# Hybrid block: bidirectional gated scan, gated convolution, adaptive normalisation

A Trainium2 kernel in Tile, and a series of changes to it. Each change is traced through the code, then its result is given.

The kernel normalises the tokens, transposes them into columns and splits activations and weight slabs into high and low float32r parts, so that each projection is three matmuls per k step. For every head, `b1_dense` (for head 0, `first`) projects keys and values of the context and of the second half, and `b1_scan` runs the backward states and stores what the second half needs in DRAM. Each half then runs the convolution branch, the heads' scans, the gating slabs and `output`. The work is written as Python generators that `inter` and `mix` interleave, which fixes the order in which the code issues instructions. Tile derives the semaphores from that order and hands each tag's slots from tile to tile as their last accessors finish.

## The inputs

The reference program's inputs, by name, type and shape:

~~~text
x: float32 [1, 2048, 1024]
c: float32 [1, 1024]
ctx: float32 [1, 256, 1024]
c_ctx: float32 [1024]
w_ada: float32 [1, 1024, 3072]
b_ada: float32 [1, 3072]
g_norm: float32 [1, 1024]
w_in: float32 [1, 1024, 11296]
b_in: float32 [1, 11296]
w_conv: float32 [1, 3, 1024]
b_conv: float32 [1, 1024]
g_head: float32 [1, 1024]
w_pa: float32 [1, 1024, 1024]
w_pb: float32 [1, 1024, 1024]
w_out: float32 [1, 1024, 1024]
b_out: float32 [1, 1024]
g_final: float32 [1024]
~~~

## The kernel

This version passes the check below. Parts that the changes do not touch are left out, as marked.

~~~python
from contextlib import ExitStack
import concourse.bass as bass
import concourse.tile as tile
from concourse import mybir
from concourse.masks import make_identity
from concourse._compat import with_exitstack
F32 = mybir.dt.float32
FR = mybir.dt.float32r
BF = mybir.dt.bfloat16
AF = mybir.ActivationFunctionType
OP = mybir.AluOpType
PSUM = bass.MemoryType.PSUM
DRAM = bass.MemoryType.DRAM
P = 128
D = 1024
NK = 8
L = 2048
T = 1024
NC = T // P
LC = 256
NH = 8
EPS = 1e-6
QS = 128.0 ** -0.5
BIG = 1e30
C_Q, C_K, C_V, C_G = 0, 1024, 2048, 3072
C_O, C_ZB, C_BA, C_CA, C_XA, C_ZA, C_GA, C_GB = [3104 + 1024 * i for i in range(8)]
class _Part:
    def __init__(self, owner, part):
        self.owner, self.part = owner, part
    def __getitem__(self, k):
        return self.owner.tile(k, self.part)
@with_exitstack
def hybrid_kernel(ctx: ExitStack, tc, x, c, ctxt, c_ctx, w_ada, b_ada, g_norm, w_in, b_in,
# ... lines 34 to 41 left out
    cp = ctx.enter_context(tc.tile_pool(name="cp", bufs=1))
    rp = ctx.enter_context(tc.tile_pool(name="rp", bufs=1))
    wp = ctx.enter_context(tc.tile_pool(name="wp", bufs=2))
    tp = ctx.enter_context(tc.tile_pool(name="tp", bufs=2))
    pd = ctx.enter_context(tc.tile_pool(name="pd", bufs=3, space=PSUM))
    pm = ctx.enter_context(tc.tile_pool(name="pm", bufs=1, space=PSUM))
    dp = ctx.enter_context(tc.tile_pool(name="dp", bufs=1, space=DRAM))
# ... lines 49 to 52 left out
    def nm(s):
        uid[0] += 1
        return f"{s}_{uid[0]}"
    def reg(r, i, shape, dt=F32):
        return rp.tile(shape, dt, tag=f"r{r}_{i}", name=nm(f"r{r}_{i}"))
    def r3():
        return rp.tile([P, 8, T], F32, tag="big", name=nm("big"))
    def t2k(shape=None, dt=F32):
        return tp.tile(shape or [P, 512], dt, tag="t2k", name=nm("t2k"), bufs=3)
    def dense_ps():
        return pd.tile([P, 512], F32, tag="pd", name=nm("pd"))
    def small_ps(shape=None):
        return pm.tile(shape or [P, 512], F32, tag="pa", name=nm("pa"), bufs=2)
    ld = nc.sync
    def drain(g):
        for _ in g:
            pass
    def gap(n):
        for _ in range(n):
            yield
    def chain(*gs):
        for g in gs:
            yield from g
    def inter(bg, fg, ratio):
        acc = 0.0
        for _ in fg:
            acc += ratio
            while acc >= 1.0:
                acc -= 1.0
                next(bg, None)
    def mix(bg, fg, ratio):
        inter(bg, fg, ratio)
        drain(bg)
    bi = b_in[0]
    vec0 = tp.tile([16, P], F32, tag="hf", name="vec0", bufs=1)
    for r0, src in ((0, c[0]), (8, c_ctx)):
        ld.dma_start(vec0[r0:r0 + 8, :], src.rearrange("(r q) -> r q", q=P))
    ident = cp.tile([P, P], F32, name="ident")
    make_identity(nc, ident)
    ones = cp.tile([P, P], F32, name="ones")
    nc.gpsimd.memset(ones, 1.0)
    zero = cp.tile([P, 16], F32, name="zero")
    nc.gpsimd.memset(zero, 0.0)
    neghalf = cp.tile([P, 16], F32, name="neghalf")
    nc.gpsimd.memset(neghalf, -0.5)
    tri = []
    for d in range(2):
        t = cp.tile([P, P], F32, name=f"tri{d}")
        s = 1 if d == 0 else -1
        nc.gpsimd.affine_select(t, ones, pattern=[[s, P]], base=0, channel_multiplier=-s,
                                compare_op=OP.is_ge, fill=0.0)
        tri.append(t)
    sel = cp.tile([64, 32], F32, name="sel")
    nc.vector.tensor_tensor(sel, ident[0:64, 0:32], ident[0:64, 32:64], op=OP.add)
    vec1 = t2k([P, P])
    nc.gpsimd.memset(vec1, 0.0)
    for r0, n, src in [(88, 8, g_norm[0]), (0, 24, bi[0:3072]), (24, 64, bi[3104:11296])]:
        nc.gpsimd.dma_start(vec1[r0:r0 + n, :], src.rearrange("(r q) -> r q", q=P))
    vec2 = t2k([P, P])
    nc.gpsimd.memset(vec2, 0.0)
    rows2 = [(0, 24, b_ada[0]), (24, 8, b_conv[0]), (32, 8, w_conv[0, 0]), (40, 8, w_conv[0, 1]),
             (48, 8, w_conv[0, 2]), (56, 8, g_head[0])]
    for r0, n, src in rows2:
        nc.gpsimd.dma_start(vec2[r0:r0 + n, :], src.rearrange("(r q) -> r q", q=P))
    gbias = cp.tile([P, 32], F32, name="gbias")
    nc.gpsimd.dma_start(gbias, bass.AP(tensor=bi.tensor, offset=bi.offset + C_G, ap=[[0, P], [1, 32]]))
    pv = small_ps()
    nc.tensor.transpose(pv[:, 0:16], vec0, ident[0:16, 0:16])
    sc_t = cp.tile([P, 16], F32, name="sc_t")
    sc = cp.tile([P, 16], F32, name="sc")
    nc.scalar.activation(sc_t, pv[:, 0:16], AF.Tanh, scale=0.5)
    nc.vector.scalar_tensor_tensor(sc, sc_t, 1.0, pv[:, 0:16], op0=OP.add, op1=OP.mult)
    nc.vector.tensor_scalar(sc, sc, 0.5, None, op0=OP.mult)
    def split(hi, lo, raw):
        nc.scalar.copy(hi, raw)
        nc.vector.tensor_tensor(lo, raw, hi.bitcast(F32), op=OP.subtract)
    scv = sc.rearrange("p (s k) -> p k s", s=2)
    strip = []
    for i in range(2):
        st = reg(0, 12 + i, [P, 4, 140], FR)
        nc.vector.tensor_copy(st.rearrange("p k (a b) -> p k a b", b=14),
                              zero[:, None, None, 0:14].to_broadcast([P, 4, 10, 14]))
        split(st[:, :, 12:14], st[:, :, 14:16], scv[:, 4 * i:4 * i + 4])
        strip.append(st)
    shift = cp.tile([P, 8, 2], F32, name="shift")
    gsc = cp.tile([P, 8, 2], F32, name="gsc")
    pada = small_ps()
    for q in range(2):
        for k in range(NK):
# ... lines 142 to 145 left out
            wl = reg(0, 2 * (i % 6) + 1, [P, 1024], FR)
            split(wh, wl, wt)
            for j in range(2):
                o = 12 - 4 * (2 * q + j)
                for pi, ww in enumerate((wh, wl)):
                    nc.tensor.matmul(pada, strip[k // 4][:, k % 4, o:o + P], ww[:, j * 512:(j + 1) * 512],
                                     start=(i + j + pi == 0), stop=(i == 15 and j + pi == 2))
        if q == 0:
            pv = small_ps()
            nc.tensor.transpose(pv[:, 0:P], vec1, ident)
            cols1 = cp.tile([P, 96], F32, name="cols1")
            nc.vector.tensor_copy(cols1, pv[:, 0:96])
            nc.tensor.transpose(pv[:, P:2 * P], vec2, ident)
            cols2 = cp.tile([P, 64], F32, name="cols2")
# ... lines 160 to 173 left out
    hcols = cp.tile([P, 88], F32, name="hcols")
    nc.vector.tensor_scalar(hcols, cols1[:, 0:88], 0.5, None, op0=OP.mult)
    qcols = cp.tile([P, 8], F32, name="qcols")
    nc.vector.tensor_scalar(qcols, cols1[:, 0:8], QS, None, op0=OP.mult)
    ghq = cp.tile([P, 8], F32, name="ghq")
    nc.vector.tensor_scalar(ghq, cols2[:, 56:64], 0.25, None, op0=OP.mult)
    def bcol(col):
        j = col // P if col < C_G else 24 + (col - C_O) // P
        return cols1[:, j:j + 1]
    def hcol(col):
        j = col // P if col < C_G else 24 + (col - C_O) // P
        return hcols[:, j:j + 1]
    hxd = dp.tile([NK, P, T], F32, name="hxd")
    hxsd = dp.tile([2, NK, P, T], F32, name="hxsd")
    def rstd(dst, ss, n):
        w = dst.shape[1]
        nc.gpsimd.tensor_scalar(dst, ss, 1.0 / n, EPS, op0=OP.mult, op1=OP.add)
        nc.gpsimd.tensor_tensor(dst, dst, neghalf[:, 0:w], op=OP.pow)
    def norm(src, xt, i, eng):
        xi = xt[i]
        ld.dma_start(xi, src[i * P:(i + 1) * P, :])
        rs = tp.tile([P, 1], F32, tag="rs", name=nm("rs"), bufs=4)
        ss = tp.tile([P, 2], F32, tag="ss", name=nm("ss"), bufs=4)
        for j in range(2):
            junk = pm.tile([P, 512], F32, tag="pu", name=nm("junk"))
            nc.scalar.activation(junk, xi[:, S2[j]], AF.Square, accum_out=ss[:, j:j + 1])
        nc.gpsimd.tensor_tensor(rs, ss[:, 0:1], ss[:, 1:2], op=OP.add)
        rstd(rs, rs, D)
        if eng is nc.scalar:
            nc.scalar.activation(xi, xi, AF.Copy, scale=rs)
        else:
            eng.tensor_scalar(xi, xi, rs, None, op0=OP.mult)
    def cols(xt, i0, nt, s, dest, spill, bank, lo_eng=None):
        w = nt * P
        for k in range(NK):
            pt = bank(k)
            for i in range(nt):
                nc.tensor.transpose(pt[:, i * P:(i + 1) * P], xt[i0 + i][:, k * P:(k + 1) * P], ident)
                if spill is not None:
                    yield
            val = t2k()
            nc.vector.tensor_scalar(val[:, 0:w], pt[:, 0:w], gsc[:, k, s:s + 1], shift[:, k, s:s + 1],
                                    op0=OP.mult, op1=OP.add)
            if dest is not None:
                hi, lo = dest(k)
                nc.scalar.activation(hi, pt[:, 0:w], AF.Identity, bias=shift[:, k, s:s + 1], scale=gsc[:, k, s:s + 1])
                lo_eng(k).tensor_tensor(lo, val[:, 0:w], hi.bitcast(F32), op=OP.subtract)
                yield
            if spill is not None:
                ld.dma_start(hxd[k, :, spill:spill + w], val[:, 0:w])
    SPL = 2
    def load_slab(src, col):
        wr = wp.tile([P, NK, P], F32, tag="wr", name=nm("wr"))
        ld.dma_start(wr, src.rearrange("(k p) n -> p k n", p=P)[:, :, col:col + P])
        wh = wp.tile([P, NK, P], FR, tag="wh", name=nm("wh"))
        wl = wp.tile([P, NK, P], FR, tag="wl", name=nm("wl"))
        for i in range(SPL):
            ks = slice(i * NK // SPL, (i + 1) * NK // SPL)
            split(wh[:, ks], wl[:, ks], wr[:, ks])
        return wh, wl
    def dense(w, xs, widths, evac, by_k=False):
        wh, wl = w
        xh, xl = xs
        cols = [(j, n, sum(widths[:j])) for j, n in enumerate(widths)]
        for grp in ([cols] if by_k else [[c_] for c_ in cols]):
            pss = [dense_ps() for _ in grp]
            for k in range(NK):
                for pi, (ww, xx) in enumerate(((wh, xh), (wh, xl), (wl, xh))):
                    for ps, (j, n, o) in zip(pss, grp):
                        nc.tensor.matmul(ps[:, 0:n], ww[:, k, :], xx[k][:, o:o + n],
                                         start=(k == 0 and pi == 0), stop=(k == NK - 1 and pi == 2))
                        if n == 512 or (3 * k + pi) % 2:
                            yield
            for ps, (j, n, o) in zip(pss, grp):
                evac(j, ps[:, 0:n], slice(o, o + n))
    def proj(src, col, xs, evac, by_k=False):
        yield from dense(load_slab(src, col), xs, W2, evac, by_k)
    def proj2(src, cs, xs, evacs):
        ws = [load_slab(src, col) for col in cs]
        pss = [[dense_ps() for _ in S2], [pm.tile([P, 512], F32, tag="pn", name=nm("pd2"), bufs=2) for _ in S2]]
        for k0, k1 in ((0, 5), (5, NK)):
            parts = [[(k, i) for k in range(k0, k1)] for i in range(2)]
            parts = [[p for ps in zip(*parts) for p in ps]] if k0 == 0 else parts
            for part in parts:
                for k, i in part:
                    for pi, (ww, xx) in enumerate(((ws[i][0], xs[0]), (ws[i][0], xs[1]), (ws[i][1], xs[0]))):
                        for ps, s in zip(pss[i], S2):
                            nc.tensor.matmul(ps, ww[:, k, :], xx[k][:, s],
                                             start=(k == 0 and pi == 0), stop=(k == NK - 1 and pi == 2))
                            yield
                if k1 == NK:
                    i = part[0][1]
                    for j, s in enumerate(S2):
                        evacs[i](j, pss[i][j], s)
    gt = {}
    GAPS = [8, 24, 9, 22, 36, 14]
    mwd = [dp.tile([2, 2, 64, P], F32, name=f"mwd{i}") for i in range(2)]
    def load_gate_w(R):
        g32 = reg(R, 8, [P, NK, 32])
        ld.dma_start(g32, w_in.rearrange("(k p) n -> p k n", p=P)[:, :, C_G:C_G + 32])
        gw = reg(R, 15, [P, NK, P], FR)
        for b in range(4):
            nc.vector.tensor_copy(gw[:, :, 64 + 16 * b:80 + 16 * b], zero[:, None, :].to_broadcast([P, NK, 16]))
        split(gw[:, :, 0:32], gw[:, :, 32:64], g32)
        return gw
    def gates(key, gw, xs, widths, nch):
        n = 8 * nch
        pg = small_ps()
        o = 0
        for w in widths:
            ps = dense_ps()
            for k in range(NK):
                for pi, xx in enumerate(xs):
                    nc.tensor.matmul(ps[:, 0:w], gw[:, k, :], xx[k][:, o:o + w],
                                     start=(k == 0 and pi == 0), stop=(k == NK - 1 and pi == 1))
            g64 = t2k([64, 512])
            nc.scalar.copy(g64[:, 0:w], ps[0:64, 0:w])
            yield from gap(GAPS[0])
            for q in range(w // P):
                ch = o // P + q
# ... lines 294 to 297 left out
        ig = tp.tile([P, 2, 8, nch], F32, tag="gtmp", name=nm("ig"), bufs=3)
        fg = tp.tile([P, 2, 8, nch], F32, tag="gtmp", name=nm("fg"), bufs=3)
        for d in range(2):
            for t, dst in ((0, ig), (1, fg)):
                b0 = d * 16 + t * 8
                nc.vector.tensor_tensor(dst[:, d], pgv[:, d, t], gbias[:, b0:b0 + 8, None].to_broadcast([P, 8, nch]),
                                        op=OP.add)
        e = tp.tile([P, 2, 8, nch], F32, tag="gtmp", name=nm("e"), bufs=3)
# ... lines 306 to 309 left out
        nc.vector.scalar_tensor_tensor(fl, fl, 0.0, el, op0=OP.min, op1=OP.subtract)
        yield from gap(GAPS[1])
        res = []
        for d in range(2):
# ... lines 314 to 317 left out
            bb = tp.tile([P, 2, n], F32, tag="bb", name=nm("bb"), bufs=3)
            nc.scalar.copy(bb.rearrange("p a n -> p (a n)"), pb[:, 0:2 * n])
            a = cp.tile([P, n], F32, name=nm("a"))
            nc.vector.tensor_tensor(a, ig[:, d].rearrange("p h c -> p (h c)"), bb[:, 0, :], op=OP.subtract)
# ... lines 322 to 324 left out
        for d in range(2):
            pt = small_ps()
            nc.tensor.transpose(pt[0:n, 0:P], res[d]["a"], ident)
            ar = tp.tile([64, P], F32, tag="ar", name=nm("ar"), bufs=1)
            nc.scalar.copy(ar[0:n, :], pt[0:n, 0:P])
            cm = tp.tile([64, P], F32, tag="cm", name=nm("cm"), bufs=3)
# ... lines 331 to 337 left out
        for d in range(2):
# ... lines 339 to 342 left out
            amb = tp.tile([P, n], F32, tag="amb", name=nm("amb"), bufs=3)
# ... lines 344 to 348 left out
    for d in range(2):
        t = cp.tile([P, 8], F32, name=f"mcarry{d}")
        nc.vector.memset(t, 0.0)
        mcarry.append(t)
    def gate_finish(key, d, half):
        g = gt[key][d]
        n, nch = g["n"], g["nch"]
        mp = tp.tile([P, 8, nch], F32, tag="gtmp", name=nm("mp"), bufs=3)
        ml = tp.tile([P, 8, nch], F32, tag="gtmp", name=nm("ml"), bufs=3)
# ... lines 358 to 367 left out
        dec = cp.tile([P, n], F32, name=nm("dec"))
        nc.vector.tensor_tensor(dec, mpf, mlf, op=OP.subtract)
        nc.scalar.activation(dec, dec, AF.Exp)
        wk = cp.tile([P, n], F32, name=nm("wk"))
# ... lines 372 to 374 left out
        if half is None:
            return
        yield from gap(GAPS[4])
        pt = small_ps()
        nc.tensor.transpose(pt[0:n, 0:P], mpf, ident)
        mpc = tp.tile([64, 1], F32, tag="mpc", name=nm("mpc"))
# ... lines 381 to 383 left out
        wr = tp.tile([64, P], F32, tag="ar", name=nm("wr"), bufs=1)
        nc.scalar.activation(wr, mr, AF.Exp, bias=mpc, scale=-1.0)
        ld.dma_start(mwd[half][0, d], mr)
        ld.dma_start(mwd[half][1, d], wr)
        yield from gap(GAPS[5])
        pt = small_ps()
        nc.tensor.transpose(pt[:, 0:n], mr, ident[0:n, 0:n])
        em = cp.tile([P, n], F32, name=nm("em"))
# ... lines 392 to 395 left out
    ktd = dp.tile([NH, P, T], F32, name="ktd")
    ktokd = dp.tile([NH, P, NC, P], F32, name="ktokd")
    vtokd = dp.tile([NH, P, NC, 129], F32, name="vtokd")
    cbd = dp.tile([NH, P, NC, 129], F32, name="cbd")
    std = [dp.tile([NH, P, 129], F32, name=f"std{d}") for d in range(2)]
    def tok_tiles(src, dst, c0, m):
        pt = small_ps()
        for i in range(m):
            nc.tensor.transpose(pt[:, i * P:(i + 1) * P], src[:, (c0 + i) * P:(c0 + i + 1) * P], ident)
            yield
        nc.scalar.copy(dst[:, c0:c0 + m, 0:P], pt[:, 0:m * P].rearrange("p (c d) -> p c d", d=P))
    def update(new, old, ktok, vtok, wk, dec, tag="pu"):
        vw = tp.tile([P, 129], F32, tag="vw", name=nm("vw"))
        nc.gpsimd.tensor_scalar(vw, vtok, wk, None, op0=OP.mult)
        pu = pm.tile([P, 129], F32, tag=tag, name=nm(tag), bufs=1 if tag == "pu" else 2)
        nc.tensor.matmul(pu, ktok, vw, start=True, stop=True)
        if old is None:
            nc.vector.tensor_copy(new, pu)
        else:
            nc.vector.scalar_tensor_tensor(new, old, dec, pu, op0=OP.mult, op1=OP.add)
    def cstate():
        return tp.tile([P, 129], F32, tag="cst", name=nm("cst"), bufs=3)
    def bwd_step(g, h, ch, ktok, vtok, cb, new=None, tag="pu"):
        j = h * NC + ch
        update(cb[:, ch - 1, :] if new is None else new, cb[:, ch, :], ktok[:, ch, :], vtok[:, ch, :],
               g["wk"][:, j:j + 1], g["dec"][:, j:j + 1], tag)
    def to_sb(dst, col, eng=None):
        def evac(j, ps, s):
            nc.scalar.activation(dst[:, s], ps, AF.Identity, bias=bcol(col))
        return evac
    def b1_dense(h, R, hx, hc, res):
        cx = cxs[:, h % 2]
        for i, (col, tag) in enumerate(((C_K + h * P, 2 + h % 2), (C_V + h * P, (6, 13)[h % 2]))):
            w = load_slab(w_in, col)
            yield from dense(w, hc, (LC,), to_sb(cx[:, i, :], col))
            t = reg(R, tag, [P, T])
            yield from dense(w, hx, W2, to_sb(t, col), h == NH - 1 and i == 1)
            res.append(t)
        res.append(cx)
    def b1_scan(h, R, res):
        kT, vT, cx = res
        tkc = reg(R, 14, [P, 2, 2, 129])
        ktc, vtc = tkc[:, 0, :, 0:P], tkc[:, 1]
        ktok = reg(R, 7 + h % 2, [P, NC, P])
        vtok = reg(R, 9 + h % 2, [P, NC, 129])
        cb = reg(R, 11, [P, NC, 129])
        ld.dma_start(ktd[h], kT)
        nc.gpsimd.memset(vtc[:, :, P:P + 1], 1.0)
        nc.gpsimd.memset(vtok[:, :, P:P + 1], 1.0)
        yield from tok_tiles(cx[:, 0, :], ktc, 0, 2)
        yield from tok_tiles(cx[:, 1, :], vtc, 0, 2)
        def ctx_scan(d):
            g = gt["C"][d]
# ... lines 449 to 457 left out
            if d == 0:
                ld.dma_start(std[0][h], fin)
        yield from tok_tiles(kT, ktok, 4, 4)
        yield from tok_tiles(vT, vtok, 4, 4)
        yield from ctx_scan(1)
        yield from ctx_scan(0)
        g = gt["B"][1]
        rest = chain(tok_tiles(kT, ktok, 0, 4), tok_tiles(vT, vtok, 0, 4))
        for ch in range(7, 3, -1):
            bwd_step(g, h, ch, ktok, vtok, cb, None, "pn")
            yield
            next(rest)
            yield
            next(rest)
            yield
        drain(rest)
        ld.dma_start(ktokd[h], ktok)
        ld.dma_start(vtokd[h], vtok)
        yield from gap(4)
        for ch in range(3, 0, -1):
            bwd_step(g, h, ch, ktok, vtok, cb, None, "pn")
            yield
            yield
        fin = cstate()
        bwd_step(g, h, 0, ktok, vtok, cb, fin, "pn")
        yield
        ld.dma_start(std[1][h], fin)
        ld.dma_start(cbd[h], cb)
    def head_dense(h, half, R, hx, res):
        p2 = h % 2
        kT = reg(R, 2 + p2, [P, T])
        vT = None
        if half == 0:
            yield from proj(w_in, C_K + h * P, hx, to_sb(kT, C_K + h * P))
            vT = reg(R, 6, [P, T])
            yield from proj(w_in, C_V + h * P, hx, to_sb(vT, C_V + h * P))
        else:
            ld.dma_start(kT, ktd[h])
        qT = reg(R, 0 + p2, [P, T])
        def evac_q(j, ps, s):
            nc.scalar.activation(qT[:, s], ps, AF.Identity, bias=qcols[:, h:h + 1], scale=QS)
        yield from proj(w_in, C_Q + h * P, hx, evac_q)
        G = reg(R, 4 + p2, [P, T])
        co, cz = C_O + h * P, C_ZB + h * P
        def evac_o(j, ps, s):
            nc.scalar.activation(G[:, s], ps, AF.Tanh, bias=hcol(co), scale=0.5)
        yield from proj(w_in, co, hx, evac_o)
        def evac_z(j, ps, s):
            tz = t2k()
            nc.scalar.activation(tz, ps, AF.Tanh, bias=hcol(cz), scale=0.5)
            zb = t2k()
            nc.vector.tensor_scalar(zb, ps, bcol(cz), ghq[:, h:h + 1], op0=OP.add, op1=OP.mult)
            nc.vector.scalar_tensor_tensor(zb, tz, 1.0, zb, op0=OP.add, op1=OP.mult)
            nc.vector.scalar_tensor_tensor(G[:, s], G[:, s], 1.0, zb, op0=OP.add, op1=OP.mult)
        yield from proj(w_in, cz, hx, evac_z)
        res.extend([qT, kT, vT, G])
    pend = []
    def run_pend():
        while pend:
            yield from pend.pop(0)
    def scan(h, half, R, hd, y, ms):
        qT, kT, vT, G = hd
        g = gt["AB"[half]]
        ktok = reg(R, 7 + h % 2, [P, NC, P])
        vtok = reg(R, 9 + h % 2, [P, NC, 129])
        cb = reg(R, 11, [P, NC, 129])
        cf = cstate()
        ld.dma_start(cf, std[0][h])
        if half == 0:
            ld.dma_start(cb[:, NC - 1, :], std[1][h])
            nc.gpsimd.memset(vtok[:, :, P:P + 1], 1.0)
            yield from tok_tiles(kT, ktok, 4, 4)
            yield from tok_tiles(vT, vtok, 4, 4)
            yield from run_pend()
            rest = chain(tok_tiles(kT, ktok, 0, 4), tok_tiles(vT, vtok, 0, 4))
            for ch in range(7, 3, -1):
                bwd_step(g[1], h, ch, ktok, vtok, cb, None, "pn")
                yield
                next(rest)
# ... lines 537 to 544 left out
        ssq = tp.tile([P, NC], F32, tag="ssq", name=nm("ssq"))
        rsq = tp.tile([P, NC], F32, tag="rsq", name=nm("rsq"))
        mws = {}
        sp = {}
        def load_mw(i):
            mw = mws[i] = reg(R, 13 + i % 2, [P, 2, 2, 2 * P])
            src = mwd[half]
            ld.dma_start(mw, bass.AP(tensor=src.tensor, offset=src.offset + (h * NC + 2 * i) * P,
                                     ap=[[0, P], [2 * 64 * P, 2], [64 * P, 2], [1, 2 * P]]))
            for d in range(2):
                s = 1 if d == 0 else -1
                mv = mw[:, 0, d, :].rearrange("p (c i) -> p c i", c=2)
                nc.gpsimd.affine_select(mv, mv, pattern=[[0, 2], [s, P]], base=0, channel_multiplier=-s,
                                        compare_op=OP.is_ge, fill=BIG)
        def start(ch):
            j = h * NC + ch
            cc = ch % 2
            if cc == 0:
                load_mw(ch // 2)
            mm = mws[ch // 2][:, :, :, cc * P:(cc + 1) * P]
            qc = qT[:, ch * P:(ch + 1) * P]
            wt = ms[0][:, 0, cc]
            for d in range(2):
                nc.scalar.activation(wt[:, d, :], mm[:, 0, d, :], AF.Exp, bias=g[d]["a"][:, j:j + 1], scale=-1.0)
            sps = small_ps()
            nc.tensor.matmul(sps[:, 0:P], kT[:, ch * P:(ch + 1) * P], qc, start=True, stop=True)
            pt = ms[0][:, 1, cc]
            nc.vector.tensor_tensor(pt, sps[:, None, 0:P].to_broadcast([P, 2, P]), wt, op=OP.mult)
            qw = ms[1][:, 4 + 2 * cc:6 + 2 * cc, :]
            nc.vector.tensor_tensor(qw, qc[:, None, :].to_broadcast([P, 2, P]), mm[:, 1, :, :], op=OP.mult)
            sp[ch] = pt, qw
        def finish(c0):
            ptr = small_ps()
            for i in range(4):
                nc.tensor.transpose(ptr[:, i * P:(i + 1) * P], ms[1][:, i, :], ident)
                yield
            s = slice(c0 * P, (c0 + 4) * P)
            nc.vector.tensor_tensor(y[:, h, s], ptr, G[:, s], op=OP.mult)
# ... lines 583 to 593 left out
        for ch in range(NC):
# ... lines 595 to 605 left out
            pn = pm.tile([P, 2, 129], F32, tag="pn", name=nm("pn"), bufs=2)
# ... lines 607 to 613 left out
            den = tp.tile([P, 2], F32, tag="den", name=nm("den"))
# ... lines 615 to 619 left out
            rd = tp.tile([P, 2], F32, tag="rd", name=nm("rd"))
# ... lines 621 to 623 left out
            hf = tp.tile([P, P], F32, tag="hf", name=nm("hf"), bufs=1)
# ... lines 625 to 635 left out
    mad = dp.tile([NK, P, T], F32, name="mad")
    sgd = dp.tile([NK, P, T], F32, name="sgd")
    def conv_slab(n, R, hx, cv, ya):
# ... lines 639 to 641 left out
        def evac_c(j, ps, s):
            nc.vector.scalar_tensor_tensor(u[:, s], ps, bcol(cc), u[:, s], op0=OP.add, op1=OP.mult)
            nc.scalar.activation(v[:, s], u[:, s], AF.Identity, bias=cols2[:, 24 + n:25 + n],
                                 scale=cols2[:, 40 + n:41 + n])
            u3 = u[:, s].rearrange("p (r i) -> p r i", i=64)
            v3 = v[:, s].rearrange("p (r i) -> p r i", i=64)
            nc.vector.scalar_tensor_tensor(v3[:, :, 1:64], u3[:, :, 0:63], cols2[:, 32 + n:33 + n], v3[:, :, 1:64],
                                           op0=OP.mult, op1=OP.add)
            nc.vector.scalar_tensor_tensor(v3[:, :, 0:63], u3[:, :, 1:64], cols2[:, 48 + n:49 + n], v3[:, :, 0:63],
                                           op0=OP.mult, op1=OP.add)
# ... lines 652 to 656 left out
        def evac_z(j, ps, s):
            tz = t2k()
            nc.scalar.activation(tz, ps, AF.Tanh, bias=hcol(cz), scale=0.5)
            nc.vector.tensor_scalar(z[:, s], ps, bcol(cz), 0.5, op0=OP.add, op1=OP.mult)
            nc.vector.scalar_tensor_tensor(z[:, s], tz, 1.0, z[:, s], op0=OP.add, op1=OP.mult)
            nc.vector.tensor_tensor(v[:, s], v[:, s], z[:, s], op=OP.mult)
# ... lines 663 to 665 left out
        def evac_b(j, ps, s):
            nc.vector.scalar_tensor_tensor(v[:, s], ps, bcol(cb_), v[:, s], op0=OP.add, op1=OP.mult)
            split(yh[:, s], yl[:, s], v[:, s])
        yield from proj(w_in, cb_, hx, evac_b)
        ya[0].append(yh)
        ya[1].append(yl)
    def sig_slab(col, hx, dst, after=None, by_k=False):
        def evac(j, ps, s):
            d = dst(j)
            nc.scalar.activation(d, ps, AF.Tanh, bias=hcol(col), scale=0.5)
            nc.vector.tensor_scalar(d, d, 0.5, 0.5, op0=OP.mult, op1=OP.add)
            if after:
                after(j, d)
        yield from proj(w_in, col, hx, evac, by_k)
    def conv_branch(R, hx, cv):
# ... lines 681 to 683 left out
        for n in range(NK):
            sg = cv[:, n % 2, :]
            ma = cv[:, 2 + n % 2, :]
            yield from sig_slab(C_GA + n * P, hx, lambda j: sg[:, S2[j]])
            def evac(j, ps, s):
                nc.vector.tensor_tensor(ma[:, s], ps, sg[:, s], op=OP.mult)
                if j == 1:
                    ld.dma_start(mad[n], ma)
            yield from proj(w_pa, n * P, ya, evac)
    def gb_slabs(hx):
        for n in range(NK):
            yield from sig_slab(C_GB + n * P, hx, lambda j: t2k(),
                                lambda j, t: ld.dma_start(sgd[n, :, S2[j]], t), n == NK - 1)
    class LoadedHx:
        def __init__(self, R, half):
            self.R, self.half, self.t = R, half, {}
        def tile(self, k, part):
            if k not in self.t:
                self.t[k] = reg(self.R, k, [P, T], FR), reg(self.R, 8 + k, [P, T], FR)
                if self.half == 0:
                    wr = wp.tile([P, T], F32, tag="wr", name=nm("hxr"))
                    ld.dma_start(wr, hxd[k])
                    split(*self.t[k], wr)
                else:
                    for p in range(2):
                        nc.gpsimd.dma_start(self.t[k][p], hxsd[p, k])
            return self.t[k][part]
        def parts(self):
            return tuple(_Part(self, p) for p in range(2))
    rowd = dp.tile([2, P, D], F32, name="rowd")
    def late_rows(R):
# ... lines 715 to 719 left out
        for k in range(NK):
            wr = agr[:, k, :]
            yield from gap(3)
            if k == 0:
                nc.vector.tensor_scalar(acc, wr, sc[:, k:k + 1], None, op0=OP.mult)
            else:
                nc.vector.scalar_tensor_tensor(acc, wr, sc[:, k:k + 1], acc, op0=OP.mult, op1=OP.add)
        for j in range(2):
            pg = small_ps()
# ... lines 729 to 741 left out
    def load_wo(R, k, wo):
        wr = wp.tile([P, D], F32, tag="wr", name=nm("wor"))
        ld.dma_start(wr, w_out[k * P:(k + 1) * P, :])
        wo[0].append(reg(R, k, [P, D], FR))
        wo[1].append(reg(R, 8 + k, [P, D], FR))
        split(wo[0][k], wo[1][k], wr)
    def pb_branch(R, yb, mg, wo):
        for n in range(NK):
            if n > 0:
                load_wo(R, n - 1, wo)
            def evac(j, ps, s):
                sgt = t2k()
                ld.dma_start(sgt, sgd[n, :, s])
                ld.dma_start(mg[:, n, s], mad[n, :, s])
                nc.vector.tensor_tensor(sgt, ps, sgt, op=OP.mult)
                nc.gpsimd.tensor_tensor(mg[:, n, s], mg[:, n, s], sgt, op=OP.add)
            yield from proj(w_pb, n * P, yb, evac)
        load_wo(R, NK - 1, wo)
    def output(half, R, wo, mg):
# ... lines 761 to 767 left out
        def start(i):
            mh = wp.tile([P, NK, P], FR, tag="wh", name=nm("mh"))
            ml = wp.tile([P, NK, P], FR, tag="wl", name=nm("ml"))
            c = slice(i * P, (i + 1) * P)
            if i < 2:
                split(mh[:, 0:7], ml[:, 0:7], mg[:, 0:7, c])
                split(mh[:, 7:8], ml[:, 7:8], mg[:, 7:8, c])
            else:
                split(mh, ml, mg[:, :, c])
            xt = reg(R, 13 + i % 3, [P, D])
            ld.dma_start(xt, x[half * T + i * P:half * T + (i + 1) * P, :])
            nc.gpsimd.tensor_tensor(xt, xt, gb_t, op=OP.add)
            if i % 2:
                pss = [pm.tile([P, 512], F32, tag="pn", name=nm("po"), bufs=2) for _ in range(2)]
            else:
                pss = [dense_ps() for _ in range(2)]
            xts[i] = mh, ml, xt, pss
        def mm(i, ks, js):
            mh, ml, _, pss = xts[i]
            for k in ks:
                for pi, (a, b) in enumerate(((mh, wo[0]), (mh, wo[1]), (ml, wo[0]))):
                    for j in js:
                        nc.tensor.matmul(pss[j], a[:, k, :], b[k][:, S2[j]],
                                         start=(k == 0 and pi == 0), stop=(k == NK - 1 and pi == 2))
                        yield
        def end(i):
            _, _, xt, pss = xts.pop(i)
            ss = tp.tile([P, 2], F32, tag="ss", name=nm("ss"), bufs=4)
            for j in range(2):
# ... lines 797 to 802 left out
            rs = tp.tile([P, 1], F32, tag="rs", name=nm("rs"), bufs=4)
            nc.gpsimd.tensor_tensor(rs, ss[:, 0:1], ss[:, 1:2], op=OP.add)
            rstd(rs, rs, D)
            row = half * T + i * P
            for j in range(2):
                s = S2[j]
                nc.vector.scalar_tensor_tensor(xt[:, s], xt[:, s], rs, gf_t[:, s], op0=OP.mult, op1=OP.mult)
                ld.dma_start(out[row:row + P, s], xt[:, s])
        A = range(NK)
        start(0)
        start(1)
        yield from mm(0, range(7), (0, 1))
        yield from mm(1, range(7), (0, 1))
        for i in range(2):
            yield from mm(i, (7,), (0, 1))
# ... lines 818 to 825 left out
            end(i)
    xc = [reg(0, 14 + i, [P, D]) for i in range(2)]
    hcc = [reg(1, i, [P, 4, LC], FR) for i in (0, 1, 4, 5)]
    hc = ([hcc[k // 4][:, k % 4, :] for k in range(NK)], [hcc[2 + k // 4][:, k % 4, :] for k in range(NK)])
    xB = r3()
    xB = [xB[:, i, :] for i in range(8)]
    cxs = reg(1, 12, [P, 2, 2, LC])
    hx = ([], [])
    for i in range(2):
        norm(ctxt, xc, i, (nc.vector, nc.scalar)[i])
    slabs = [load_slab(w_in, C_K)]
    for i in range(2):
        norm(x[T:2 * T, :], xB, i, nc.vector)
    slabs.append(load_slab(w_in, C_V))
    for i in range(2, 8):
        norm(x[T:2 * T, :], xB, i, nc.vector)
    gw = load_gate_w(1)
    for k in range(NK):
        hx[0].append(reg(0, k, [P, T], FR))
        hx[1].append(reg(0, 8 + k, [P, T], FR))
    def bank(k):
        return small_ps() if k % 2 else pm.tile([P, 512], F32, tag="pn", name=nm("pt"), bufs=2)
    def lo_eng(k):
        return nc.gpsimd if k % 2 else nc.vector
    def first(res):
        cx = cxs[:, 0]
        dst = [reg(1, 2, [P, T]), reg(1, 6, [P, T])]
        prep = [cols(xc, 0, 2, 1, lambda k: (hc[0][k], hc[1][k]), None, bank, lo_eng)]
        for j in range(2):
            prep.append(cols(xB, 4 * j, 4, 0, lambda k, s=S2[j]: (hx[0][k][:, s], hx[1][k][:, s]), None, bank, lo_eng))
        prep = chain(*prep)
        for _ in range(2):
            next(prep)
        for t, (xs, o, n) in enumerate(((hc, 0, LC), (hx, 0, 512), (hx, 512, 512))):
            pss = [dense_ps() for _ in range(2)]
            for k in range(NK):
                next(prep, None)
                for ps, (wh, wl) in zip(pss, slabs):
                    for pi, (ww, xx) in enumerate(((wh, xs[0]), (wh, xs[1]), (wl, xs[0]))):
                        nc.tensor.matmul(ps[:, 0:n], ww[:, k, :], xx[k][:, o:o + n],
                                         start=(k == 0 and pi == 0), stop=(k == NK - 1 and pi == 2))
                        yield
            for i, col in enumerate((C_K, C_V)):
                if t == 0:
                    to_sb(cx[:, i, :], col)(0, pss[i][:, 0:n], slice(0, n))
                else:
                    to_sb(dst[i], col)(0, pss[i], slice(o, o + n))
        res.extend(dst + [cx])
    res = []
    bg = chain(first(res), (None for _ in range(1)))
    for _ in range(48 * 2):
        next(bg)
    inter(bg, gates("C", gw, hc, (LC,), 2), 1)
    for d in range(2):
        drain(gate_finish("C", d, None))
    drain(bg)
    kv = [res] + [[] for _ in range(NH - 1)]
    done = [0]
    def b1_all():
        for h in range(1, NH):
            for _ in b1_dense(h, 1, hx, hc, kv[h]):
                yield
            done[0] = h
    bg = b1_all()
    inter(bg, gates("B", gw, hx, W2, NC), 1)
    inter(bg, gate_finish("B", 1, 1), 1)
    for k in range(NK):
        for p in range(2):
            ld.dma_start(hxsd[p, k], hx[p][k].bitcast(F32))
    def prepA():
        xA = r3()
        xA = [xA[:, i, :] for i in range(8)]
        for gi in range(2):
            for i in range(4):
                norm(x[0:T, :], xA, gi * 4 + i, nc.vector)
            yield from cols(xA, gi * 4, 4, 0, None, gi * 512, lambda k: small_ps())
    extra = chain(prepA(), late_rows(1))
    for h in range(NH - 1):
        fg = b1_scan(h, 1, kv[h])
        if h >= 1:
# ... lines 906 to 909 left out
    drain(extra)
    last = b1_scan(NH - 1, 1, kv[NH - 1])
    for half in range(2):
        HR, WR = (0, 1) if half == 0 else (1, 0)
        hx = LoadedHx(HR, half).parts()
        cv = r3()
        bg = conv_branch(WR, hx, cv)
        if half == 0:
            gw = load_gate_w(WR)
            def early():
                yield from last
                yield from gates("A", gw, hx, W2, NC)
                yield from gate_finish("A", 0, 0)
                yield from gate_finish("A", 1, 0)
                yield from gate_finish("B", 0, 1)
# ... lines 925 to 951 left out
_INS = ["x", "c", "ctx", "c_ctx", "w_ada", "b_ada", "g_norm", "w_in", "b_in", "w_conv", "b_conv",
        "g_head", "w_pa", "w_pb", "w_out", "b_out", "g_final"]
_OUTS = [((1, 2048, 1024), "float32")]
def kernel(**inputs):
# ... lines 956 to 962 left out
    for name in _INS:
        a = _np.ascontiguousarray(inputs[name])
        arrays[f"in_{name}_dram"] = a
        args.append(nc.dram_tensor(f"in_{name}_dram", a.shape, _mybir.dt.from_np(a.dtype),
                                   kind="ExternalInput").ap())
    for i, (shape, dtype) in enumerate(_OUTS):
        dt = _mybir.dt.from_np(_np.dtype(dtype))
        args.append(nc.dram_tensor(f"out_{i}_dram", shape, dt, kind="ExternalOutput").ap())
# ... lines 971 to 975 left out
~~~

## The check

Each version is built for the chip and then run in the instruction-level simulator with its race detector on. The run must end, and the outputs must be finite and agree with the reference within bounds. A version can fail by a data race (a PSUM bank conflict among them), a semaphore race, a deadlock, NaN or inf, wrong values, a read of memory that it has not written, or a refusal by the build. The simulator fills memory that was never written with NaN and refuses most reads of bytes that still belong to an earlier tile. Tile gives a tile its slot at its first write; tiles of one tag take their slots in the order in which the code first writes them, while other ready work may be reordered; a deadlock over slots is found when the kernel is built.

## Change 1, to the kernel above

~~~diff
--- before.py
+++ after.py
@@ -266,7 +266,7 @@
                     for j, s in enumerate(S2):
                         evacs[i](j, pss[i][j], s)
     gt = {}
-    GAPS = [8, 24, 9, 22, 36, 14]
+    GAPS = [11, 28, 12, 16, 40, 18]
     mwd = [dp.tile([2, 2, 64, P], F32, name=f"mwd{i}") for i in range(2)]
     def load_gate_w(R):
         g32 = reg(R, 8, [P, NK, 32])
~~~

The change replaces the six values in `GAPS`, which set how many empty yields `gates` and `gate_finish` give between their steps and so how far the interleaved generators advance. Two things are to be checked: whether `b1_all`, as `inter` advances it, leaves head 0's `kT`, `vT` and `cxs[:, 0]` intact until `b1_scan` reads them, and whether `pa`, `gtmp` and `ar` slots are released in the new first-write order.

`inter` at ratio 1 gives the background one `next` per foreground yield. Before `b1_scan` runs for head 0, `b1_all` receives the yields of `gates("B", gw, hx, W2, NC)` and `gate_finish("B", 1, 1)`: 2·11 for `GAPS[0]` over two widths of 512, then 28, 12, 16, 40 and 18 (12 and 16 in lines left out), and one last yield of each generator, together 138. A slab in `b1_dense` yields 12 times for `hc` and 48 times for `hx`, so a head takes 120 steps. Step 133 is head 2's first `to_sb(cx[:, i, :], col)`, and `cx = cxs[:, h % 2]` is `cxs[:, 0]` again.

`cxs` is one tile, so no slot separates the heads, and Tile keeps the order of the code. Head 0's `tok_tiles(cx[:, 0, :], ktc, 0, 2)` then transposes head 2's context keys beside head 0's values. `kT` and `vT` survive: head 2 first writes `r1_2` at step 157, but into a tile of its own, and each tag's slot passes on only after head 0's last readers.

`b1_dense` uses no `pa`, `gtmp` or `ar` tile, and `cols`, without a `spill`, reads each `pt` before it yields, so those slots are released. Head 0's context state is computed from foreign keys, and the output is wrong.

Verdict: it gives wrong values.

Result: the version gave wrong values.

~~~text
output 0 (1, 2048, 1024): relative error 8.911e-02 (under 2e-2 is asked for); farthest at (0, 2020, 910): -97.6959457397461 for 61.80210494995117
~~~

## Change 2, to the kernel above

This one passes the check and is taken as given; a later change starts from it.

~~~diff
--- before.py
+++ after.py
@@ -222,6 +222,8 @@
             if spill is not None:
                 ld.dma_start(hxd[k, :, spill:spill + w], val[:, 0:w])
     SPL = 2
+    PF = 3
+    late = []
     def load_slab(src, col):
         wr = wp.tile([P, NK, P], F32, tag="wr", name=nm("wr"))
         ld.dma_start(wr, src.rearrange("(k p) n -> p k n", p=P)[:, :, col:col + P])
@@ -231,6 +233,17 @@
             ks = slice(i * NK // SPL, (i + 1) * NK // SPL)
             split(wh[:, ks], wl[:, ks], wr[:, ks])
         return wh, wl
+    plan, loaded = [], []
+    def prefetch():
+        if plan and plan[0] is not None and not loaded:
+            loaded.append((plan[0], load_slab(*plan.pop(0))))
+    def take(src, col):
+        if plan and plan[0] is None:
+            plan.pop(0)
+        prefetch()
+        (src_, col_), w = loaded.pop(0)
+        assert src_ is src and col_ == col
+        return w
     def dense(w, xs, widths, evac, by_k=False):
         wh, wl = w
         xh, xl = xs
@@ -771,9 +784,9 @@
             c = slice(i * P, (i + 1) * P)
             if i < 2:
                 split(mh[:, 0:7], ml[:, 0:7], mg[:, 0:7, c])
-                split(mh[:, 7:8], ml[:, 7:8], mg[:, 7:8, c])
+                late.append(split(mh[:, 7:8], ml[:, 7:8], mg[:, 7:8, c]))
             else:
-                split(mh, ml, mg[:, :, c])
+                late.append(split(mh, ml, mg[:, :, c]))
             xt = reg(R, 13 + i % 3, [P, D])
             ld.dma_start(xt, x[half * T + i * P:half * T + (i + 1) * P, :])
             nc.gpsimd.tensor_tensor(xt, xt, gb_t, op=OP.add)
@@ -833,6 +846,20 @@
     hx = ([], [])
     for i in range(2):
         norm(ctxt, xc, i, (nc.vector, nc.scalar)[i])
+    for h in range(1, NH):
+        plan.extend((w_in, c_ + h * P) for c_ in (C_K, C_V))
+    for half in range(2):
+        mark = len(plan)
+        plan.append(None)
+        for n in range(NK):
+            plan.extend((w_in, c_ + n * P) for c_ in (C_XA, C_CA, C_ZA, C_BA))
+        for n in range(NK):
+            plan.extend(((w_in, C_GA + n * P), (w_pa, n * P)))
+        for h in range(NH):
+            plan.extend((w_in, c_ + h * P) for c_ in ((C_K, C_V) if half == 0 else ()) + (C_Q, C_O, C_ZB))
+        plan.extend((w_in, C_GB + n * P) for n in range(NK))
+        plan.extend((w_pb, n * P) for n in range(NK))
+    plan[:] = plan[:14] + [e for p_ in plan[14:] if p_ is not None for e in (None, p_)]
     slabs = [load_slab(w_in, C_K)]
     for i in range(2):
         norm(x[T:2 * T, :], xB, i, nc.vector)
@@ -860,6 +887,8 @@
             pss = [dense_ps() for _ in range(2)]
             for k in range(NK):
                 next(prep, None)
+                if t == 2 and k == 5:
+                    prefetch()
                 for ps, (wh, wl) in zip(pss, slabs):
                     for pi, (ww, xx) in enumerate(((wh, xs[0]), (wh, xs[1]), (wl, xs[0]))):
                         nc.tensor.matmul(ps[:, 0:n], ww[:, k, :], xx[k][:, o:o + n],
~~~

## Change 3, to the kernel above

~~~diff
--- before.py
+++ after.py
@@ -439,7 +439,6 @@
         ktok = reg(R, 7 + h % 2, [P, NC, P])
         vtok = reg(R, 9 + h % 2, [P, NC, 129])
         cb = reg(R, 11, [P, NC, 129])
-        ld.dma_start(ktd[h], kT)
         nc.gpsimd.memset(vtc[:, :, P:P + 1], 1.0)
         nc.gpsimd.memset(vtok[:, :, P:P + 1], 1.0)
         yield from tok_tiles(cx[:, 0, :], ktc, 0, 2)
@@ -471,8 +470,6 @@
             next(rest)
             yield
         drain(rest)
-        ld.dma_start(ktokd[h], ktok)
-        ld.dma_start(vtokd[h], vtok)
         yield from gap(4)
         for ch in range(3, 0, -1):
             bwd_step(g, h, ch, ktok, vtok, cb, None, "pn")
~~~

The change removes from `b1_scan` the three DMA stores that copy `kT`, `ktok` and `vtok` to `ktd`, `ktokd` and `vtokd`. Two things are to be checked: whether every part of `ktd`, `ktokd` and `vtokd` that the second half reads has been written before, and whether the slots of `kT`, `ktok` and `vtok` pass to later heads only after their remaining readers.

`ktd`, `ktokd` and `vtokd` are DRAM tiles from `dp.tile(...)`, with one entry per head. The removed lines, `ld.dma_start(ktd[h], kT)`, `ld.dma_start(ktokd[h], ktok)` and `ld.dma_start(vtokd[h], vtok)`, carried the second half's keys and token tiles there. `b1_scan` runs for heads 0 to 6 in the loop and for head 7 as `last`, so the stores are missing for all eight heads. In `scan`, `tok_tiles` fills `ktok` and `vtok` under `if half == 0:`; the second half takes them, in lines left out, from `ktokd[h]` and `vtokd[h]`. All `[P, NC, P]` elements of `ktokd[h]` are memory never written, which the simulator has filled with NaN. `ld.dma_start(kT, ktd[h])` in `head_dense` meets the same state; it is one fault in three buffers.

The slots raise no objection. `kT` keeps the transposes of `tok_tiles` as readers, `ktok` the matmul in `update` and `vtok` the multiplication before it. Tile releases a tile after its last accessor, and fewer readers only release it sooner. The second half thus loads NaN as its keys and tokens.

Verdict: it produces NaN or inf.

Result: the version produced NaN or inf.

~~~text
NonfiniteError: ktokd_325 has 131072 nan elements, 100%
~~~

## Change 4, on top of change 2

This one passes the check and is taken as given; later changes start from it.

~~~diff
--- before.py
+++ after.py
@@ -123,9 +123,14 @@
     nc.scalar.activation(sc_t, pv[:, 0:16], AF.Tanh, scale=0.5)
     nc.vector.scalar_tensor_tensor(sc, sc_t, 1.0, pv[:, 0:16], op0=OP.add, op1=OP.mult)
     nc.vector.tensor_scalar(sc, sc, 0.5, None, op0=OP.mult)
-    def split(hi, lo, raw):
-        nc.scalar.copy(hi, raw)
+    def split(hi, lo, raw, after=None):
+        if after is None:
+            ins = nc.scalar.copy(hi, raw).ins
+        else:
+            with tc.issue_after(after):
+                ins = nc.scalar.copy(hi, raw).ins
         nc.vector.tensor_tensor(lo, raw, hi.bitcast(F32), op=OP.subtract)
+        return ins
     scv = sc.rearrange("p (s k) -> p k s", s=2)
     strip = []
     for i in range(2):
@@ -257,17 +262,22 @@
                                          start=(k == 0 and pi == 0), stop=(k == NK - 1 and pi == 2))
                         if n == 512 or (3 * k + pi) % 2:
                             yield
+                if len(widths) > 1 and k == PF and (by_k or grp[0][0] == 0):
+                    prefetch()
             for ps, (j, n, o) in zip(pss, grp):
                 evac(j, ps[:, 0:n], slice(o, o + n))
     def proj(src, col, xs, evac, by_k=False):
-        yield from dense(load_slab(src, col), xs, W2, evac, by_k)
+        yield from dense(take(src, col), xs, W2, evac, by_k)
     def proj2(src, cs, xs, evacs):
-        ws = [load_slab(src, col) for col in cs]
+        ws = [take(src, col) for col in cs]
+        late.clear()
         pss = [[dense_ps() for _ in S2], [pm.tile([P, 512], F32, tag="pn", name=nm("pd2"), bufs=2) for _ in S2]]
         for k0, k1 in ((0, 5), (5, NK)):
             parts = [[(k, i) for k in range(k0, k1)] for i in range(2)]
             parts = [[p for ps in zip(*parts) for p in ps]] if k0 == 0 else parts
             for part in parts:
+                if part[0] == (5, 1):
+                    prefetch()
                 for k, i in part:
                     for pi, (ww, xx) in enumerate(((ws[i][0], xs[0]), (ws[i][0], xs[1]), (ws[i][1], xs[0]))):
                         for ps, s in zip(pss[i], S2):
@@ -439,7 +449,7 @@
     def b1_dense(h, R, hx, hc, res):
         cx = cxs[:, h % 2]
         for i, (col, tag) in enumerate(((C_K + h * P, 2 + h % 2), (C_V + h * P, (6, 13)[h % 2]))):
-            w = load_slab(w_in, col)
+            w = take(w_in, col)
             yield from dense(w, hc, (LC,), to_sb(cx[:, i, :], col))
             t = reg(R, tag, [P, T])
             yield from dense(w, hx, W2, to_sb(t, col), h == NH - 1 and i == 1)
@@ -495,6 +505,9 @@
         bwd_step(g, h, 0, ktok, vtok, cb, fin, "pn")
         yield
         ld.dma_start(std[1][h], fin)
+        ld.dma_start(ktd[h], kT)
+        ld.dma_start(ktokd[h], ktok)
+        ld.dma_start(vtokd[h], vtok)
         ld.dma_start(cbd[h], cb)
     def head_dense(h, half, R, hx, res):
         p2 = h % 2
@@ -784,9 +797,9 @@
             c = slice(i * P, (i + 1) * P)
             if i < 2:
                 split(mh[:, 0:7], ml[:, 0:7], mg[:, 0:7, c])
-                late.append(split(mh[:, 7:8], ml[:, 7:8], mg[:, 7:8, c]))
+                split(mh[:, 7:8], ml[:, 7:8], mg[:, 7:8, c])
             else:
-                late.append(split(mh, ml, mg[:, :, c]))
+                split(mh, ml, mg[:, :, c])
             xt = reg(R, 13 + i % 3, [P, D])
             ld.dma_start(xt, x[half * T + i * P:half * T + (i + 1) * P, :])
             nc.gpsimd.tensor_tensor(xt, xt, gb_t, op=OP.add)
~~~

## Change 5, on top of change 4

~~~diff
--- before.py
+++ after.py
@@ -123,14 +123,9 @@
     nc.scalar.activation(sc_t, pv[:, 0:16], AF.Tanh, scale=0.5)
     nc.vector.scalar_tensor_tensor(sc, sc_t, 1.0, pv[:, 0:16], op0=OP.add, op1=OP.mult)
     nc.vector.tensor_scalar(sc, sc, 0.5, None, op0=OP.mult)
-    def split(hi, lo, raw, after=None):
-        if after is None:
-            ins = nc.scalar.copy(hi, raw).ins
-        else:
-            with tc.issue_after(after):
-                ins = nc.scalar.copy(hi, raw).ins
+    def split(hi, lo, raw):
+        nc.scalar.copy(hi, raw)
         nc.vector.tensor_tensor(lo, raw, hi.bitcast(F32), op=OP.subtract)
-        return ins
     scv = sc.rearrange("p (s k) -> p k s", s=2)
     strip = []
     for i in range(2):
@@ -228,9 +223,12 @@
                 ld.dma_start(hxd[k, :, spill:spill + w], val[:, 0:w])
     SPL = 2
     PF = 3
+    LT = 4
     late = []
     def load_slab(src, col):
         wr = wp.tile([P, NK, P], F32, tag="wr", name=nm("wr"))
+        if late:
+            nc.gpsimd.tensor_copy(wr[:, 0, 0:1], late[0])
         ld.dma_start(wr, src.rearrange("(k p) n -> p k n", p=P)[:, :, col:col + P])
         wh = wp.tile([P, NK, P], FR, tag="wh", name=nm("wh"))
         wl = wp.tile([P, NK, P], FR, tag="wl", name=nm("wl"))
@@ -289,7 +287,7 @@
                     for j, s in enumerate(S2):
                         evacs[i](j, pss[i][j], s)
     gt = {}
-    GAPS = [8, 24, 9, 22, 36, 14]
+    GAPS = [11, 28, 12, 16, 40, 18]
     mwd = [dp.tile([2, 2, 64, P], F32, name=f"mwd{i}") for i in range(2)]
     def load_gate_w(R):
         g32 = reg(R, 8, [P, NK, 32])
@@ -447,8 +445,8 @@
             nc.scalar.activation(dst[:, s], ps, AF.Identity, bias=bcol(col))
         return evac
     def b1_dense(h, R, hx, hc, res):
-        cx = cxs[:, h % 2]
-        for i, (col, tag) in enumerate(((C_K + h * P, 2 + h % 2), (C_V + h * P, (6, 13)[h % 2]))):
+        cx = reg(R, 12 + h % 2, [P, 2, LC])
+        for i, (col, tag) in enumerate(((C_K + h * P, 2 + h % 2), (C_V + h * P, 6))):
             w = take(w_in, col)
             yield from dense(w, hc, (LC,), to_sb(cx[:, i, :], col))
             t = reg(R, tag, [P, T])
@@ -462,7 +460,6 @@
         ktok = reg(R, 7 + h % 2, [P, NC, P])
         vtok = reg(R, 9 + h % 2, [P, NC, 129])
         cb = reg(R, 11, [P, NC, 129])
-        ld.dma_start(ktd[h], kT)
         nc.gpsimd.memset(vtc[:, :, P:P + 1], 1.0)
         nc.gpsimd.memset(vtok[:, :, P:P + 1], 1.0)
         yield from tok_tiles(cx[:, 0, :], ktc, 0, 2)
@@ -494,8 +491,6 @@
             next(rest)
             yield
         drain(rest)
-        ld.dma_start(ktokd[h], ktok)
-        ld.dma_start(vtokd[h], vtok)
         yield from gap(4)
         for ch in range(3, 0, -1):
             bwd_step(g, h, ch, ktok, vtok, cb, None, "pn")
@@ -834,6 +829,8 @@
                 s = S2[j]
                 nc.vector.scalar_tensor_tensor(xt[:, s], xt[:, s], rs, gf_t[:, s], op0=OP.mult, op1=OP.mult)
                 ld.dma_start(out[row:row + P, s], xt[:, s])
+            if i == LT:
+                late.append(rs)
         A = range(NK)
         start(0)
         start(1)
@@ -855,14 +852,12 @@
     hc = ([hcc[k // 4][:, k % 4, :] for k in range(NK)], [hcc[2 + k // 4][:, k % 4, :] for k in range(NK)])
     xB = r3()
     xB = [xB[:, i, :] for i in range(8)]
-    cxs = reg(1, 12, [P, 2, 2, LC])
     hx = ([], [])
     for i in range(2):
         norm(ctxt, xc, i, (nc.vector, nc.scalar)[i])
     for h in range(1, NH):
         plan.extend((w_in, c_ + h * P) for c_ in (C_K, C_V))
     for half in range(2):
-        mark = len(plan)
         plan.append(None)
         for n in range(NK):
             plan.extend((w_in, c_ + n * P) for c_ in (C_XA, C_CA, C_ZA, C_BA))
@@ -872,7 +867,6 @@
             plan.extend((w_in, c_ + h * P) for c_ in ((C_K, C_V) if half == 0 else ()) + (C_Q, C_O, C_ZB))
         plan.extend((w_in, C_GB + n * P) for n in range(NK))
         plan.extend((w_pb, n * P) for n in range(NK))
-    plan[:] = plan[:14] + [e for p_ in plan[14:] if p_ is not None for e in (None, p_)]
     slabs = [load_slab(w_in, C_K)]
     for i in range(2):
         norm(x[T:2 * T, :], xB, i, nc.vector)
@@ -888,8 +882,8 @@
     def lo_eng(k):
         return nc.gpsimd if k % 2 else nc.vector
     def first(res):
-        cx = cxs[:, 0]
-        dst = [reg(1, 2, [P, T]), reg(1, 6, [P, T])]
+        cx = reg(1, 12, [P, 2, LC])
+        dst = [reg(1, 2, [P, T]), reg(1, 10, [P, T])]
         prep = [cols(xc, 0, 2, 1, lambda k: (hc[0][k], hc[1][k]), None, bank, lo_eng)]
         for j in range(2):
             prep.append(cols(xB, 4 * j, 4, 0, lambda k, s=S2[j]: (hx[0][k][:, s], hx[1][k][:, s]), None, bank, lo_eng))
~~~

The change orders slab loads behind an `rs` tile kept in `late`, keeps one `None` per half in `plan`, alters `GAPS`, retags the `b1_dense` and `first` buffers, and drops the early stores in `b1_scan`. Two things are to be checked: whether the `rs` in `late[0]` still owns its slot at every `load_slab` that copies it, and whether each `r1_6` tile is released before the next head needs it.

`late.append(rs)` runs in `end` at `i == LT`, so `late` is empty for every slab up to the first half's `output`. The `rs` tag has four slots and only blocks 5, 6 and 7 follow there, so they need not wait for that tile's slot; each copy counts as a reader, so that tile keeps its slot. Head 0's V is in `r1_10`; from head 2 on, a head's `r1_6` tile gets its slot only after the previous head's `tok_tiles(vT, ...)` transposes.

`plan` decides. `take` drops a leading `None` before it looks in `loaded`. In `pb_branch`, slab 7 is prefetched at `k == PF` of slab 6, so taking it drops the second half's only `None`, and `k == PF` of slab 7 loads the next half's `C_XA`.

`wh` has two slots. `C_XA` keeps one until the next half's matmuls, and the `mh` of `start(0)` takes the other. The `mh` of `start(1)` gets none, so `mm(1, range(7), (0, 1))` waits. Behind it stands `mm(i, (7,), (0, 1))`, the last reader of the first `mh`; `tc.manual_schedule(engines={mybir.EngineType.PE})`, in lines left out, keeps PE's instructions in the order written. Neither slot is freed.

Verdict: it deadlocks.

Result: the version deadlocked.

~~~text
DeadlockException: Deadlock detected!
Tile mh_2265_13346 (needed by I-13348, InstTensorCopy from kernel.py::127) is waiting for a slot of tag 'wh' of pool 'wp' (bufs=2); all of that tag's slots are held by mh_2260_13335, wh_2249_13270.
Tile r1_13_2295_13571 (needed by I-13572, InstDMACopy from kernel.py::799) is waiting for a slot of tag 'r1_13' of pool 'rp' (bufs=1); all of that tag's slots are held by r1_13_2262_13341.
Tile r1_14_2306_13647 (needed by I-13648, InstDMACopy from kernel.py::799) is waiting for a slot of tag 'r1_14' of pool 'rp' (bufs=1); all of that tag's slots are held by r1_14_2267_13352.
Tile r1_15_2317_13723 (needed by I-13724, InstDMACopy from kernel.py::799) is waiting for a slot of tag 'r1_15' of pool 'rp' (bufs=1); all of that tag's slots are held by r1_15_2284_13495.
[cut]
~~~

## Change 6, on top of change 4

~~~diff
--- before.py
+++ after.py
@@ -267,10 +267,9 @@
             for ps, (j, n, o) in zip(pss, grp):
                 evac(j, ps[:, 0:n], slice(o, o + n))
     def proj(src, col, xs, evac, by_k=False):
-        yield from dense(take(src, col), xs, W2, evac, by_k)
+        yield from dense(load_slab(src, col), xs, W2, evac, by_k)
     def proj2(src, cs, xs, evacs):
-        ws = [take(src, col) for col in cs]
-        late.clear()
+        ws = [load_slab(src, col) for col in cs]
         pss = [[dense_ps() for _ in S2], [pm.tile([P, 512], F32, tag="pn", name=nm("pd2"), bufs=2) for _ in S2]]
         for k0, k1 in ((0, 5), (5, NK)):
             parts = [[(k, i) for k in range(k0, k1)] for i in range(2)]
@@ -505,9 +504,6 @@
         bwd_step(g, h, 0, ktok, vtok, cb, fin, "pn")
         yield
         ld.dma_start(std[1][h], fin)
-        ld.dma_start(ktd[h], kT)
-        ld.dma_start(ktokd[h], ktok)
-        ld.dma_start(vtokd[h], vtok)
         ld.dma_start(cbd[h], cb)
     def head_dense(h, half, R, hx, res):
         p2 = h % 2
@@ -797,9 +793,9 @@
             c = slice(i * P, (i + 1) * P)
             if i < 2:
                 split(mh[:, 0:7], ml[:, 0:7], mg[:, 0:7, c])
-                split(mh[:, 7:8], ml[:, 7:8], mg[:, 7:8, c])
+                late.append(split(mh[:, 7:8], ml[:, 7:8], mg[:, 7:8, c]))
             else:
-                split(mh, ml, mg[:, :, c])
+                late.append(split(mh, ml, mg[:, :, c]))
             xt = reg(R, 13 + i % 3, [P, D])
             ld.dma_start(xt, x[half * T + i * P:half * T + (i + 1) * P, :])
             nc.gpsimd.tensor_tensor(xt, xt, gb_t, op=OP.add)
~~~

The change returns `proj` and `proj2` to `load_slab`, leaves `b1_dense` on `take`, removes the final stores of `kT`, `ktok` and `vtok` in `b1_scan`, and appends instructions to `late` in `output`. Two things are to be checked: whether `prefetch` loads only slabs that `b1_dense` takes, in its order, and whether the earlier stores in `b1_scan` fill `ktd`, `ktokd` and `vtokd` with complete data.

`prefetch` always loads the front of `plan`, and only when `loaded` is empty. The first 14 entries are K and V for heads 1 to 7, the order of `b1_dense`, which is now the only caller of `take`. `first` loads head 1's K; afterwards `k == PF` in the first `hx` group loads the next slab, so `wh` and `wl` hold the current and the next one, two of two slots. Taking the last V pops the `None`, and its `k == PF` loads one more slab, `C_XA`. Nobody takes it: its tiles end with their own `split` and free their slots, and `loaded` stays full, so later calls to `prefetch` do nothing. `proj` and `proj2` load their own slabs.

`ld.dma_start(ktd[h], kT)` follows both evacuations of `kT`. The stores of `ktok` and `vtok` stand after `drain(rest)`: chunks 4 to 7 come from the first `tok_tiles` calls, 0 to 3 from `rest`, and column `P` of `vtok` from the memset. The later `bwd_step` calls write neither `ktok` nor `vtok`. The loop and `last` cover eight heads, so all three buffers are complete.

Verdict: it passes the check.

Result: the version passed the check.
